# A change to a kernel

A Trainium2 kernel in Tile. Each change is traced through the code before it is run; then its result is given, and at the end why.

## The inputs

From the reference program:

~~~python
D_MODEL = 1024
BATCH = 1
SEQ = 512
DEPTH = 1
DEC_BATCH = 8
DEC_SEQ = 16
PAST_LEN = 1024
CHUNK = 64
N_MEM = 256
EPS = 1e-6
A_HEADS = 8
A_HEAD_DIM = 64
A_WIDTH = A_HEADS * A_HEAD_DIM
A_PAST_CHUNKS = 8
A_WINDOW = A_PAST_CHUNKS * CHUNK
A_BAND = A_WINDOW + CHUNK
A_MAX_REL = 128
A_N_REL = 2 * A_MAX_REL + 1
B_HEADS = 4
B_HEAD_DIM = 128
B_WIDTH = B_HEADS * B_HEAD_DIM
B_CONV = 4
C_HEADS = 16
C_HEAD_DIM = 64
C_INNER = C_HEADS * C_HEAD_DIM
C_GROUPS = 2
C_STATE = 128
C_XBC = C_INNER + 2 * C_GROUPS * C_STATE
C_CONV = 4
X_HEADS = 4
X_HEAD_DIM = D_MODEL // X_HEADS
D_FF = 2816
F_CONV = 3
IN_SPLITS = (3 * A_WIDTH, 3 * B_WIDTH, B_HEADS, B_HEADS, B_WIDTH, C_INNER, C_XBC, C_HEADS, 3 * D_MODEL)
N_IN = 3 * A_WIDTH + 3 * B_WIDTH + 2 * B_HEADS + B_WIDTH + C_INNER + C_XBC + C_HEADS + 3 * D_MODEL
kernel_name = 'hybrid_chunk_stream_encoder_step'
~~~

The reference program's inputs, by name, type and shape:

~~~text
x_prompt: float32 [1, 512, 1024]
x_sample: float32 [8, 16, 1024]
cache_attn_k: float32 [1, 8, 512, 8, 64]
cache_attn_v: float32 [1, 8, 512, 8, 64]
state_b_conv: float32 [1, 8, 3, 1536]
state_b_rec: float32 [1, 8, 4, 128, 128]
state_c_conv: float32 [1, 8, 3, 1536]
state_c_ssm: float32 [1, 8, 16, 64, 128]
state_ffn_conv: float32 [1, 8, 2, 2816]
cache_mem_k: float32 [1, 8, 256, 4, 256]
cache_mem_v: float32 [1, 8, 256, 4, 256]
mem_prompt: float32 [1, 256, 1024]
norm_mix: float32 [1, 1024]
w_in: float32 [1, 1024, 9240]
a_rel_bias: float32 [1, 257, 8]
b_conv_w: float32 [1, 4, 1536]
b_a_log: float32 [1, 4]
b_dt_bias: float32 [1, 4]
b_norm: float32 [1, 128]
c_conv_w: float32 [1, 4, 1536]
c_conv_b: float32 [1, 1536]
c_dt_bias: float32 [1, 16]
c_a_log: float32 [1, 16]
c_d: float32 [1, 16]
c_norm: float32 [1, 1024]
w_br_a: float32 [1, 512, 1024]
w_br_b: float32 [1, 512, 1024]
w_br_c: float32 [1, 1024, 1024]
w_out: float32 [1, 1024, 1024]
norm_x: float32 [1, 1024]
norm_mem: float32 [1, 1024]
wx_q: float32 [1, 1024, 1024]
wx_k: float32 [1, 1024, 1024]
wx_v: float32 [1, 1024, 1024]
wx_o: float32 [1, 1024, 1024]
norm_ffn: float32 [1, 1024]
w_up: float32 [1, 1024, 5632]
f_conv_w: float32 [1, 3, 2816]
f_conv_b: float32 [1, 2816]
w_down: float32 [1, 2816, 1024]
norm_final: float32 [1024]
~~~

## The kernel

This version passes the check below. Parts that the changes do not touch are left out, as marked.

~~~python
from contextlib import ExitStack
import concourse.bass as bass
import concourse.tile as tile
from concourse import mybir
from concourse.masks import make_identity
F32 = mybir.dt.float32
F32R = mybir.dt.float32r
I32 = mybir.dt.int32
AF = mybir.ActivationFunctionType
ALU = mybir.AluOpType
AX = mybir.AxisListType
PSUM = bass.MemoryType.PSUM
DRAM = bass.MemoryType.DRAM
P = 128
D = 1024
NK = 8
NT = 5
TOK = 640
HALF = 320
FF = 2816
NFF = 22
EPS = 1e-6
NEG = -3.0e38
FA, FS, FB, FC, FP, FX = 0.3, 0.85, 1.0, 1.8, 1.2, 0.5
NGA, NGB, NGC = 5, 2, 5
FN, FR = 2.5, 1.8
FBS, FCP, FCS = 1.2, 1.5, 1.5
NWS = 1
LS, LC, LX = 3, 3, 3
SEQ = (0, 1, 2, 4, 3)
LQ = 1
SKA = 3
MAGIC = float(0x5F3759DF)
NU = 41
NQ = 16
NW = 6
NS = 18
class Enc:
    def __init__(self, ctx, tc, I, O):
        self.tc, self.nc, self.I, self.O = tc, tc.nc, I, O
        e = ctx.enter_context
        self.cst = e(tc.tile_pool(name="cst", bufs=1))
        self.xp4 = e(tc.tile_pool(name="xp4", bufs=4))
        self.up = e(tc.tile_pool(name="up", bufs=NU))
        self.wp = e(tc.tile_pool(name="wp", bufs=NW))
        self.qp = e(tc.tile_pool(name="qp", bufs=NQ))
        self.xpp = e(tc.tile_pool(name="xpp", bufs=2))
        self.sm = e(tc.tile_pool(name="sm", bufs=NS))
        self.ps = e(tc.tile_pool(name="ps", bufs=2, space=PSUM))
        self.dr = e(tc.tile_pool(name="dr", bufs=1, space=DRAM))
        self.n = 0
        self.units, self.posts, self.ended, self.done, self.credit = [], [], [], set(), 0.0
    def nm(self, s):
        self.n += 1
        return f"{s}{self.n}"
    def U(self, s, dt=F32, shape=(P, TOK)):
        return self.up.tile(list(shape), dt, name=self.nm(s), tag="U")
    def Q(self, s):
        return self.qp.tile([P, P], F32, name=self.nm(s), tag="Q")
    def SM(self, s, shape, dt=F32):
        return self.sm.tile(list(shape), dt, name=self.nm(s), tag="sm")
    def C(self, s, shape, dt=F32):
        return self.cst.tile(list(shape), dt, name=s, tag=s)
    def PD(self, s):
        return self.ps.tile([P, 2, 512], F32, name=self.nm(s), tag="D", bufs=2)
    def PP(self, s):
        return self.ps.tile([P, 512], F32, name=self.nm(s), tag="P", bufs=4)
    def add(self, name, gen, after=()):
        self.units.append((name, gen, set(after)))
    def tick(self):
        self.posts = [p for p in self.posts if next(p[1], self) is not self]
        for name in [n for n in self.ended if all(p[0] != n for p in self.posts)]:
            self.ended.remove(name)
            self.done.add(name)
    def post(self, gen):
        if gen is not None and next(gen, self) is not self:
            self.posts.append((self.units[0][0] if self.units else None, gen))
    def step(self):
        if not self.units or not self.units[0][2] <= self.done:
            return None
        name, gen, _ = self.units[0]
        for us in gen:
            return us
        self.units.pop(0)
        if any(p[0] == name for p in self.posts):
            self.ended.append(name)
        else:
            self.done.add(name)
        return 0.0
    def pump(self, us):
        self.credit += us
        while self.credit > 0:
            c = self.step()
            if c is None:
                self.credit = 0.0
                break
            self.credit -= c
    def need(self, *names):
        for name in names:
            while name not in self.done:
                if self.step() is None:
                    assert name in self.ended, name
                    self.tick()
    def drive(self, gen, k=1.0):
        for us in gen:
            self.pump(us * k)
# ... lines 107 to 120 left out
    def fmj(self, wk, X, post, m=P, c=0, nm="fm", split=False):
# ... lines 122 to 124 left out
        X = X() if callable(X) else X
# ... lines 126 to 141 left out
        def part(pair, ps, ks):
            for j, t in enumerate(pair):
                for k in ks:
                    wh, wl = wk[k]
                    xh, xl = X[k]
                    s = slice((t - t0) * P, (t - t0 + 1) * P)
                    for p, (a, b) in enumerate(((xh, wh), (xl, wh), (xh, wl))):
                        self.mm(ps[:, j, :256], a[:, s], b,
                                start=(k == 0 and p == 0), stop=(k == n - 1 and p == 2))
                    if k % 2:
                        yield 0.64
# ... lines 153 to 167 left out
    def load2(self, out, in_):
        self.nc.sync.dma_start(out, in_)
    def mm(self, out, lhsT, rhs, start=True, stop=True):
        self.nc.tensor.matmul(out, lhsT=lhsT, rhs=rhs, start=start, stop=stop)
    def tr(self, out, in_):
        b = in_.base_partition() if callable(in_.base_partition) else in_.base_partition
        k = in_.shape[0]
        self.nc.tensor.transpose(out, in_, self.ident[b:b + k, b:b + k])
    def tt(self, out, a, b, op, eng=None):
        return (eng or self.nc.vector).tensor_tensor(out, a, b, op=op)
    def stt(self, out, a, s, b, op0, op1):
        self.nc.vector.scalar_tensor_tensor(out, a, s, b, op0=op0, op1=op1)
    def act(self, out, in_, f=AF.Copy, **kw):
        self.nc.scalar.activation(out, in_, f, **kw)
    def load(self, out, in_):
        return self.nc.sync.dma_start(out, in_)
    def store(self, out, in_):
        self.nc.scalar.dma_start(out, in_)
    def split(self, h, l, x, eng=None):
        self.act(h, x)
        self.tt(l, x, h.bitcast(F32), ALU.subtract, eng)
    def rsqrt(self, v_in, scale, eps, post=1.0):
        nc, n = self.nc, v_in.shape[1]
        v = self.SM("v", [P, n])
        yi = self.SM("yi", [P, n], I32)
        t = self.SM("t", [P, n])
        nc.vector.tensor_scalar(v, v_in, scale, eps, op0=ALU.mult, op1=ALU.add)
# ... lines 195 to 205 left out
        return y
    def sumsq(self, x, acc):
        n = x.shape[1]
        junk = self.Q("junk") if n <= P else self.U("junk", shape=(P, n))
        self.act(junk[:, :n], x, AF.Square, accum_out=acc)
    def weights(self, w, c0, width, k0, nk, engs=None, loose=False):
        per = 8 * P // width
        out = []
        for a in range(0, nk, per):
            n = min(per, nk - a)
            out += self.split_w(self.raw(w, c0, width, k0 + a, n), n, width, engs, loose)
        return out
    def raw(self, w, c0, width, k0, n):
        raw = self.wp.tile([P, 8 * P // width, width], F32, name=self.nm("raw"), tag="raw", bufs=2)
        src = w[k0 * P:(k0 + n) * P, c0:c0 + width]
        self.last_raw = self.load(raw[:, :n, :], src.rearrange("(k p) c -> p k c", p=P))
        return raw
    def split_w(self, raw, n, width, engs=None, loose=False):
        out = []
        half = raw.shape[1] // 2
        for b in range(0, n, half):
            m = min(half, n - b)
            h, l = ((self.U("w" + a, F32R, (P, half, width)) if loose else
                     self.wp.tile([P, half, width], F32R, name=self.nm("w" + a), tag="w" + a)) for a in "hl")
# ... lines 230 to 237 left out
    def ones(self, name):
        t = self.C(name, [P, P])
        self.nc.gpsimd.memset(t, 1.0)
        return t
    def keep(self, t, pattern, base, cm):
        v = t
        if len(pattern) == 2:
            v = t.rearrange("p (a b) -> p a b", b=pattern[1][1])
        self.nc.gpsimd.affine_select(out=v, in_=v, pattern=pattern, compare_op=ALU.is_ge, fill=0.0,
                                     base=base, channel_multiplier=cm)
    def block(self, t, b):
        self.keep(t, [[-b, P // b], [0, b]], 0, 1)
        self.keep(t, [[b, P // b], [0, b]], b - 1, -1)
# ... lines 251 to 292 left out
    def loads(self):
        I = self.I
# ... lines 295 to 323 left out
    def params(self):
        nc = self.nc
        self.vec = []
        for j, n in enumerate(self.nrows):
            ps = self.PP("vps")
            self.tr(ps[:, :n], self.rows.pop(0)[:n, :])
            o = self.C(f"vec{j}", [P, n])
            self.act(o, ps[:, :n], scale=0.5)
            self.vec.append(o)
        self.nega = self.C("nega", [P, 20])
        self.act(self.nega, self.hp[:, 20:40], AF.Exp)
        nc.vector.tensor_single_scalar(self.nega, self.nega, -1.0, op=ALU.mult)
    def vc(self, name, i):
        j, r = self.vcol[name]
        return self.vec[j][:, r + i:r + i + 1]
    def conv_states(self):
        self.cstate = {}
        while self.cs:
            key, nf, rows, f0, n, t = self.cs.pop(0)
            if f0 == 0:
                self.cstate[key] = self.C(f"st_{key}", [P, nf, rows])
            ps = self.PP("csp")
            for j in range(n):
                self.tr(ps[:, j * rows:(j + 1) * rows], t[:rows, j * P:(j + 1) * P])
            self.act(self.cstate[key][:, f0:f0 + n, :], ps[:, :n * rows].rearrange("p (a b) -> p a b", b=rows))
    def rel_table(self):
        self.relt = self.dr.tile([P, 8, 384], F32, name="relt")
        t = self.U("rel", shape=(8, 384))
        self.load(t[:, 127:384], self.I["a_rel_rev"])
        self.nc.vector.tensor_copy(t[:, 0:127], t[:, 127:128].broadcast_to([8, 127]))
        self.store(self.relt.rearrange("q h c -> h q c"), t.unsqueeze(1).broadcast_to([8, P, 384]))
    def rel_ap(self, h, nq, c0, n):
        return bass.AP(tensor=self.relt.tensor, offset=self.relt.offset + h * 384 + 127 + c0,
                       ap=[[8 * 384 - 1, nq], [1, n]])
    def grow(self, g):
        out = []
        for j in range(2):
            t = self.U("grow", shape=(P, 512))
            self.load(t, g[j * 512:(j + 1) * 512].partition_broadcast(P))
            out.append(t)
        return out
    def XT(self, nm):
        t = [[self.xp4.tile([P, 4, TOK], F32R, name=self.nm(nm + a), tag="X", bufs=4) for _ in range(2)] for a in "hl"]
        return t, [(t[0][k // 4][:, k % 4, :], t[1][k // 4][:, k % 4, :]) for k in range(NK)]
    def token_norm(self, xs):
        nc, n = self.nc, len(xs)
        ss = self.SM("ss", [P, 2, n])
        for i, x in enumerate(xs):
            for j in range(2):
                self.sumsq(x[j][:, :512], ss[:, j, i:i + 1])
        return self.inv_rms(ss)
    def inv_rms(self, ss):
# ... lines 376 to 389 left out
        for _ in range(3):
            self.tt(t, y, w, ALU.mult)
            self.tt(t, t, y, ALU.mult)
            self.stt(y, t, 1.5, y, ALU.add, ALU.mult)
        return y
    def norm_tile(self, x, r, g):
        for j in range(2):
            xn = self.U("xn", shape=(P, 512))
            self.stt(xn, x[j][:, :512], r, g[j], ALU.mult, ALU.mult)
            ps = self.PP("nps")
            for i in range(4):
                self.tr(ps[:, i * P:(i + 1) * P], xn[:, i * P:(i + 1) * P])
            yield j, ps.rearrange("p (a b) -> p a b", b=P)
    def norm_T(self, x, gain, to, groups=((0, 1), (2, 3), (4,))):
        (H, L), _ = to
        r = None
        for tiles, nxt in zip(groups, groups[1:] + (None,)):
            r = r or self.token_norm([x[t] for t in tiles])
            yield FR
            rn = self.token_norm([x[t] for t in nxt]) if nxt else None
            for i, t in enumerate(tiles):
                s = slice(t * P, (t + 1) * P)
                for j, ps in self.norm_tile(x[t], r[:, i:i + 1], gain):
                    self.act(H[j][:, :, s], ps)
                    self.tt(L[j][:, :, s], ps, H[j][:, :, s].bitcast(F32), ALU.subtract)
                    yield FR
            r = rn
    def load_x(self, t):
        src = self.I["x_prompt"][0, t * P:(t + 1) * P] if t < 4 else \
            self.I["x_sample"].rearrange("b s d -> (b s) d")
        out = []
        for j in range(2):
            x = self.U("x", shape=(P, 512))
            self.load(x, src[:, j * 512:(j + 1) * 512])
            out.append(x)
        return out
    def conv(self, ps, key, f, hist, taps, bias, lt):
        nc = self.nc
        step = hist + 16
        base = hist + 512
        xp = self.xpp.tile([P, 688], F32, name=self.nm("xp"), tag="xp")
        nc.gpsimd.memset(xp[:, :hist], 0.0)
        smp = xp[:, base:base + 8 * step].rearrange("p (b c) -> p b c", c=step)
        nc.vector.tensor_copy(smp[:, :, :hist], self.cstate[key][:, f, :].rearrange("p (b c) -> p b c", c=hist))
        self.act(xp[:, hist:hist + HALF], ps[:, 0, :HALF])
        self.act(xp[:, hist + HALF:base], ps[:, 1, :192])
        self.act(smp[:, :, hist:], ps[:, 1, 192:HALF].rearrange("p (b c) -> p b c", c=16))
        t, i, nb = lt
        nc.gpsimd.tensor_copy(t[:, i * hist:(i + 1) * hist], xp[:, 512:512 + hist])
        nc.gpsimd.tensor_copy(
            t[:, (nb + 8 * i) * hist:(nb + 8 * i + 8) * hist].rearrange("p (b c) -> p b c", c=hist),
            xp[:, 512 + step:512 + 9 * step].rearrange("p (b c) -> p b c", c=step)[:, :, :hist])
        n = base + 8 * step - hist
        acc = self.xpp.tile([P, 688], F32, name=self.nm("xc"), tag="xc")
        if bias is None:
            nc.vector.tensor_scalar(acc[:, :n], xp[:, :n], taps[0], None, op0=ALU.mult)
        else:
            nc.vector.tensor_scalar(acc[:, :n], xp[:, :n], taps[0], bias, op0=ALU.mult, op1=ALU.add)
        for i in range(1, hist + 1):
            self.stt(acc[:, :n], xp[:, i:i + n], taps[i], acc[:, :n], ALU.mult, ALU.add)
        return acc[:, :512], acc[:, base:base + 8 * step].rearrange("p (b c) -> p b c", c=step)[:, :, :16]
    def silu_conv(self, ps, key, f, hist, taps, bias, lt, nm):
        ap, as_ = self.conv(ps, key, f, hist, taps, bias, lt)
        o = self.U(nm)
        os = o[:, 512:].rearrange("p (b c) -> p b c", c=16)
        self.act(o[:, :512], ap, AF.Tanh)
        self.act(os, as_, AF.Tanh)
        self.stt(o[:, :512], o[:, :512], 1.0, ap, ALU.add, ALU.mult)
        self.stt(os, os, 1.0, as_, ALU.add, ALU.mult)
        return o
    def store_conv(self, lt, cols, hist, op, os):
        t, _, nb = lt
        pt = self.PP("cst")
        n = 9 * hist * nb
        (self.tr if n > 64 else lambda o, x: self.mm(o, x, self.ident))(pt[:n, :P], t[:, :n])
        o = self.Q("cso")
        self.act(o[:n, :], pt[:n, :P])
        s = os[0].rearrange("b i c -> (b i) c")
        for i, c in enumerate(cols):
            self.store(op[0, 0, :, c:c + P], o[i * hist:(i + 1) * hist, :])
            self.store(s[:, c:c + P], o[(nb + 8 * i) * hist:(nb + 8 * i + 8) * hist, :])
    def decays(self, X):
        nc = self.nc
        w = self.I["w_in"][0]
        raw = self.wp.tile([P, 8, 32], F32, name="rawd", tag="raw", bufs=2)
# ... lines 475 to 487 left out
        self.tick()
        sb = self.U("dsb")
        self.act(sb.rearrange("p (a b) -> p a b", a=2), ps[:, :, :HALF])
        self.post(self.decays_post(sb))
    def decays_post(self, sb):
        nc = self.nc
        yield
        raw_ = self.Q("draw")[:, :5 * 24].rearrange("p (a b) -> p a b", b=24)
        p1, p2 = self.tr5(lambda t: sb[:, t * P:(t + 1) * P])
        for o, p in ((raw_[:, 0:4, :], p1), (raw_[:, 4:5, :], p2[:, :P])):
            nc.vector.tensor_reduce(o, p.rearrange("p (t j c) -> p t c j", j=4, c=32)[:, :, 0:24, :], axis=AX.X, op=ALU.add)
        self.beta = self.C("beta", [P, NT, 4])
        self.act(self.beta, raw_[:, :, 0:4], AF.Tanh, scale=0.5)
        nc.vector.tensor_scalar(self.beta, self.beta, 0.5, 0.5, op0=ALU.mult, op1=ALU.add)
        x = self.Q("spx")[:, :5 * 20].rearrange("p (a b) -> p a b", b=20)
        bc = self.hp[:, 0:20].unsqueeze(1).broadcast_to([P, NT, 20])
        self.tt(x, raw_[:, :, 4:24], bc, ALU.add)
        e = self.Q("spe")[:, :5 * 20].rearrange("p (a b) -> p a b", b=20)
        self.stt(e, x, -1.0, x, ALU.mult, ALU.max)
        self.act(e, e, AF.Exp, scale=-1.0)
        s = self.Q("sps")[:, :5 * 20].rearrange("p (a b) -> p a b", b=20)
        nc.vector.tensor_single_scalar(s, e, 2.0, op=ALU.add)
# ... lines 510 to 515 left out
        for k in range(7, 0, -1):
            self.stt(p, p, 1.0 / (2 * k + 1), s2, ALU.add, ALU.mult)
        self.stt(p, p, 1.0, s, ALU.add, ALU.mult)
        nc.vector.tensor_single_scalar(x, x, 0.0, op=ALU.max)
        self.sp = self.C("sp", [P, NT, 20])
        self.stt(self.sp, p, 2.0, x, ALU.mult, ALU.add)
        self.g = self.C("g", [P, NT, 20])
        self.tt(self.g, self.sp, self.nega.unsqueeze(1).broadcast_to([P, NT, 20]), ALU.mult)
        yield
        yield
        pc = self.PP("pcum")
        gp = self.g[:, 0:4, :].rearrange("p a b -> p (a b)")
        gs = self.g[:, 4, :]
        self.mm(pc[:, 0:80], self.mi, gp)
        self.mm(pc[:, 80:100], self.mi_s, gs)
        self.mm(pc[:, 100:180], self.ms, gp)
        self.mm(pc[:, 180:200], self.ms_s, gs)
        self.mm(pc[:, 200:280], self.one, gp)
        gb = self.C("gb", [P, 8, 4])
        self.tt(gb, self.blkc.unsqueeze(2).broadcast_to([P, 8, 4]),
                gs[:, 0:4].unsqueeze(1).broadcast_to([P, 8, 4]), ALU.mult)
        self.mm(pc[:, 280:312], self.one, gb.rearrange("p a b -> p (a b)"))
        ex = self.C("dex", [P, 312])
        self.act(ex, pc[:, :312], AF.Exp)
        self.gc = self.C("gc", [P, NT, 20])
        nc.vector.tensor_copy(self.gc, pc[:, 0:100].rearrange("p (a b) -> p a b", b=20))
        self.egc = ex[:, 0:100].rearrange("p (a b) -> p a b", b=20)
        self.erem = ex[:, 100:200].rearrange("p (a b) -> p a b", b=20)
        self.etot = ex[:, 200:280].rearrange("p (a b) -> p a b", b=20)
        self.etot_s = ex[:, 280:312].rearrange("p (a b) -> p a b", b=4)
        self.negc = self.C("negc", [P, NT, 4])
        nc.vector.tensor_single_scalar(self.negc, self.egc[:, :, 0:4], -1.0, op=ALU.mult)
        self.kdsc = self.C("kdsc", [P, NT, 4])
        self.tt(self.kdsc, self.erem[:, :, 0:4], self.beta, ALU.mult)
        self.dt = self.sp[:, :, 4:20]
        yield
        p1 = self.PP("gct")
        self.tr(p1[:20 * NT, :P], self.gc.rearrange("p a b -> p (a b)"))
        self.act(sb[:20 * NT, :P], p1[:20 * NT, :P])
        self.gcd = self.dr.tile([NT, 20, P], F32, name="gcd")
        self.store(self.gcd.rearrange("t h c -> (t h) c"), sb[:20 * NT, :P])
    def decay(self, out, t, h, eng=None):
        c = self.gc[:, t, h:h + 1]
        (eng or self.nc.vector).tensor_scalar(out, out, c, c, op0=ALU.min, op1=ALU.subtract)
    def tr5(self, src, cols=None):
        p1, p2 = self.PP("t5a"), self.PP("t5b")
        for t in range(4):
            self.tr(p1[:, t * P:(t + 1) * P], src(t))
        self.tr(p2[:, :P], src(4))
        return p1, p2
    def gdn_dense(self, h, X):
        nc = self.nc
        w = self.I["w_in"][0]
        bc3 = lambda ap, n: ap.unsqueeze(2).broadcast_to([P, n, P])
        r5 = lambda t: t.rearrange("p (a b) -> p a b", b=P)
        res = self.RB[h] = {}
        lt = self.Q("lt")
        def post(kind):
            f = kind * 4 + h
            def run(ps):
                c = self.silu_conv(ps, "b", f, 3, [self.vc("bcw", i * 12 + f) for i in range(4)], None,
                                   (lt, kind, 3), "bc")
# ... lines 578 to 595 left out
                if kind == 0:
                    r = self.rsqrt(ss, 1.0, EPS)
                    sc = res["sc"] = self.SM("bsc", [P, 5, NT])
                    rq, rk = r[:, :NT], r[:, NT:]
                    self.stt(sc[:, 0, :], ss[:, NT:], EPS, rk, ALU.add, ALU.mult)
                    self.tt(sc[:, 1, :], rk, rk, ALU.mult)
                    self.tt(sc[:, 2, :], sc[:, 1, :], self.kdsc[:, :, h], ALU.mult)
                    self.tt(sc[:, 1, :], sc[:, 1, :], self.beta[:, :, h], ALU.mult)
                    nc.vector.tensor_single_scalar(sc[:, 3, :], rq, P ** -0.5, op=ALU.mult)
                    self.stt(sc[:, 4, :], rq, 1.0 / P ** 2, rq, ALU.mult, ALU.mult)
                if kind < 2:
                    return
                self.store_conv((lt, 0, 3), [j * 512 + h * P for j in range(3)], 3,
                                self.O["b_conv_prompt"], self.O["b_conv_sample"])
                sc = res["sc"]
                self.tt(r5(res["kd"]), r5(res["kd"]), bc3(sc[:, 2, :], NT), ALU.mult, nc.gpsimd)
                o = res["v"] = self.U("btm")
                self.tt(r5(o[:, :512]), r5(p1), bc3(sc[:, 0, 0:4], 4), ALU.mult)
                nc.vector.tensor_scalar(o[:, 512:], p2[:, :P], sc[:, 0, 4:5], None, op0=ALU.mult)
            return run
        def gate(ps):
            gs = self.U("gs")
            gv = gs.rearrange("p (a b) -> p a b", a=2)
            self.act(gv, ps[:, :, :HALF], AF.Tanh, scale=0.5)
            self.stt(gv, gv, 1.0, ps[:, :, :HALF], ALU.add, ALU.mult)
            res["gs"] = gs
        for kind in (1, 0, 2):
            f = kind * 4 + h
            yield from self.fmj(lambda: self.weights(w, 1536 + f * P, P, 0, NK), X, post(kind), nm="bps")
        yield from self.fmj(lambda: self.weights(w, 3080 + h * P, P, 0, NK), X, gate, nm="gps")
    def gdn_solve(self, h):
        nc = self.nc
        R = self.RB[h]
        gp = nc.vector
        r5 = lambda t: t.rearrange("p (a b) -> p a b", b=P)
        b4 = lambda m: m.unsqueeze(1).broadcast_to([P, 4, P])
        b5 = lambda m: m.unsqueeze(1).broadcast_to([P, NT, P])
        kT, qT, kqs = R["k"], R["q"], R["kqs"]
        qS = kqs[:, :, 1, :]
        t5 = lambda x, t: x[:, t * P:(t + 1) * P]
        kx = lambda t: t5(kT, t)
        qx = lambda t: t5(qT, t) if t < 4 else qS
        db = self.U("db")
        self.load(r5(db), self.gcd[:, h, :].partition_broadcast(P))
        yield FBS
        for t in range(NT):
            self.decay(t5(db, t), t, h)
        self.act(db, db, AF.Exp)
        yield FBS
        self.tt(r5(db), r5(db), R["sc"][:, 1, :].unsqueeze(2).broadcast_to([P, NT, P]), ALU.mult, gp)
        ai = self.U("ai")
        self.tt(r5(ai[:, :512]), r5(db[:, :512]), b4(self.mi), ALU.mult, gp)
        self.tt(ai[:, 512:], db[:, 512:], self.mi_s, ALU.mult, gp)
        def pair(lf, rf):
            p1, p2 = self.PP("pa"), self.PP("pb")
            for t in range(4):
                self.mm(t5(p1, t), lf(t), rf(t))
            self.mm(p2[:, :P], lf(4), rf(4))
            return p1, p2
        um = self.U("um")
        p1, p2 = pair(kx, kx)
        yield FBS
        self.tt(um[:, :512], p1, db[:, :512], ALU.mult)
        self.tt(um[:, 512:], p2[:, :P], db[:, 512:], ALU.mult)
        mt = ai
        p1, p2 = pair(kx, qx)
        yield FBS
        self.tt(mt[:, :512], p1, ai[:, :512], ALU.mult)
        self.tt(mt[:, 512:], p2[:, :P], ai[:, 512:], ALU.mult)
        dn = lambda m, n: m.unsqueeze(1).broadcast_to([P, n, 32])
        pk = self.U("pk", shape=(P, 4, NT, 32))
        Y, L, E, F = (pk[:, i] for i in range(4))
        for b in range(4):
            r = slice(32 * b, 32 * b + 32)
            (nc.vector.tensor_copy if b % 2 else self.act)(Y[r], r5(um)[r, :, 32 * b:32 * b + 32])
        nc.vector.transpose(L.rearrange("p a b -> p (a b)"), Y.rearrange("p a b -> p (a b)"))
        self.tt(E, Y, dn(self.lvl[0], NT), ALU.mult)
        self.tt(E, E, dn(self.idc, NT), ALU.add)
        Lf = self.U("L", shape=(P, 512))
        p1 = self.PP("t5a")
        for t in range(4):
            self.tr(t5(p1, t), t5(um, t))
        self.act(Lf, p1)
        def blocks(lf, rf, n):
            p = self.PP("pl")[:, :n * 32].rearrange("p (a b) -> p a b", b=32)
            for t in range(n):
                for b in range(4):
                    r = slice(32 * b, 32 * b + 32)
                    self.mm(p[r, t, :], lf[r, t, :], rf[r, t, :])
            return p
        yield FBS
        for i in range(1, 5):
            n = NT if i < 4 else 4
            nc.vector.transpose(F[:, :n].rearrange("p a b -> p (a b)"), E[:, :n].rearrange("p a b -> p (a b)"))
            self.tt(Y[:, :n], blocks(L, E, n), dn(self.lvl[i], n), ALU.mult)
            yield FBS / 2
            self.tt(E[:, :n], E[:, :n], blocks(F, Y, n), ALU.subtract)
            yield FBS / 2
        Ef = um
        self.tt(Ef.rearrange("p (t b c) -> p t b c", b=4, c=32), E.unsqueeze(2).broadcast_to([P, NT, 4, 32]),
                self.blk32.rearrange("p (b c) -> p b c", c=32).unsqueeze(1).broadcast_to([P, NT, 4, 32]), ALU.mult, gp)
        nc.vector.transpose(F[:, :4].rearrange("p a b -> p (a b)"), E[:, :4].rearrange("p a b -> p (a b)"))
        for n in (32, 64):
            w = lambda x: x.rearrange("p (t c) -> p t c", c=n)
            if n == 64:
                pt = self.PP("t5a")
                for t in range(4):
                    self.tr(t5(pt, t), t5(Ef, t))
                F = self.U("F", shape=(64, 4, 64))
                self.act(F, r5(pt)[:64, :, :64])
                Y = self.U("Y", shape=(64, 4, 64))
            tops = range(0, P, 2 * n)
# ... lines 708 to 712 left out
            for c in tops:
                (nc.vector.tensor_copy if c else self.act)(Y[c:c + n, :4], p1[c:c + n])
            yield FBS
            p1 = w(self.PP("pl")[:, :4 * n])
            for c in tops:
# ... lines 718 to 726 left out
        E = Ef
        R["E"], R["mt"] = E, mt
    def gdn_run(self, h):
        nc, I, O = self.nc, self.I, self.O
        gp = nc.vector
        r5 = lambda t: t.rearrange("p (a b) -> p a b", b=P)
        R = self.RB[h]
        E, mt, kT, qT, kqs, kd, v = (R[i] for i in ("E", "mt", "k", "q", "kqs", "kd", "v"))
        t5 = lambda x, t: x[:, t * P:(t + 1) * P]
        kx = lambda t: t5(kT, t)
        qx = lambda t: t5(qT, t)
        sb = [self.U("sb", shape=(P, 4, P)) for _ in range(2)]
# ... lines 739 to 742 left out
        for t in range(NT):
# ... lines 744 to 787 left out
            else:
                for j in range(2):
# ... lines 790 to 792 left out
                    self.tt(wm, wt.unsqueeze(1).broadcast_to([P, 4, P]),
                            self.blkc[:, 4 * j:4 * j + 4].unsqueeze(2).broadcast_to([P, 4, P]), ALU.mult, gp)
                    pu = self.PP("pu")
                    self.mm(pu, t5(kd, 4), wm.rearrange("p a b -> p (a b)"))
                    self.tt(sb[j], sb[j], pu.rearrange("p (a b) -> p a b", b=P), ALU.add)
                    self.store(O["b_rec_sample"][0, 4 * j:4 * j + 4, h].rearrange("b k v -> k b v"), sb[j])
            yield FB
        ss = self.SM("oss", [P, NT])
        for t in range(NT):
            self.sumsq(t5(o, t), ss[:, t:t + 1])
        sc = R["sc"]
        self.tt(ss, ss, sc[:, 4, :], ALU.mult)
        r = self.rsqrt(ss, 1.0, EPS)
        self.tt(r, r, sc[:, 3, :], ALU.mult)
        yield FB
        self.tt(r5(o), r5(o), r.unsqueeze(2).broadcast_to([P, NT, P]), ALU.mult, gp)
        p1, p2 = self.tr5(lambda t: t5(o, t))
        y = self.U("y")
        bn = self.vc("bn", 0)
        self.stt(y[:, :512], p1, bn, R["gs"][:, :512], ALU.mult, ALU.mult)
        self.stt(y[:, 512:], p2[:, :P], bn, R["gs"][:, 512:], ALU.mult, ALU.mult)
        self.YB[h] = y
    def ssd_dense(self, g, X):
# ... lines 816 to 839 left out
    def ssd_pre(self, g, t):
        nc = self.nc
        R = self.RC[g]
        B, Cc = R["B"], R["C"]
        t5 = lambda x, t: x[:, t * P:(t + 1) * P]
        r64 = lambda t: t.rearrange("p (a b) -> p a b", b=64)
        r128 = lambda t: t.rearrange("p (a b) -> p a b", b=P)
        h0 = 8 * g
        b64 = lambda a: a.unsqueeze(2).broadcast_to([P, 8, 64])
        smp = t == 4
        mi = self.mi_s if smp else self.mi
        gp = self.nc.gpsimd
        S = R[t] = {}
        mts = S["mts"] = []
        for q in range(2):
            dx = self.U("dx", shape=(P, 4, P))
            self.load(dx, self.gcd[t, 4 + h0 + 4 * q:8 + h0 + 4 * q, :].partition_broadcast(P))
            mts.append(dx)
        pcb = self.PP("pcb")
        self.mm(pcb[:, :P], t5(B, t), t5(Cc, t))
        cbm = self.Q("cbm")
        self.tt(cbm, pcb[:, :P], mi, ALU.mult)
        px = self.PP("px")
        for i in range(4):
            self.tr(t5(px, i), t5(R["xs"][i], t))
        y = S["y"] = self.U("yc", shape=(P, 512))
        self.act(y, px)
        yield FCP
        for q, dx in enumerate(mts):
            for i in range(4):
                self.decay(dx[:, i, :], t, 4 + h0 + 4 * q + i)
            self.act(dx, dx, AF.Exp)
        xdt = S["xdt"] = self.U("xdt", shape=(P, 512))
        self.tt(r64(xdt), r64(y), b64(self.dt[:, t, h0:h0 + 8]), ALU.mult)
        self.tt(r64(y), r64(y), b64(self.hp[:, 40 + h0:48 + h0]), ALU.mult, gp)
        xd = S["xd"] = self.U("xd", shape=(P, 512))
        self.tt(r64(xd), r64(xdt), b64(self.erem[:, t, 4 + h0:12 + h0]), ALU.mult, gp)
        yield FCP
        for q, dx in enumerate(mts):
            self.tt(dx, dx, cbm.unsqueeze(1).broadcast_to([P, 4, P]), ALU.mult, nc.vector)
        if smp:
            xh, xl = self.U("xdh", F32R, (P, 512)), self.U("xdl", F32R, (P, 512))
            self.split(xh, xl, xd, gp)
            b3 = self.U("b3", F32R, (96, 4, P))
            pb = self.PP("pb3")
            for r in range(0, 96, 32):
                for q in range(4):
                    self.mm(pb[r:r + 32, q * P:(q + 1) * P], B[:, 512 + 32 * q:544 + 32 * q], self.ident)
            pbv = pb.rearrange("p (a b) -> p a b", b=P)
            self.act(b3, pbv[:96])
            self.tt(b3[32:64], pbv[32:64], b3[32:64].bitcast(F32), ALU.subtract)
            yield FCP
            xs, bs = S["xs"], S["bs"] = [], []
            for q in range(4):
                xs.append(self.U("xs3", F32R, (96, 512)))
                for r, x in ((0, xh), (32, xh), (64, xl)):
                    self.store(xs[q][r:r + 32, :].bitcast(F32), x[32 * q:32 * q + 32, :].bitcast(F32))
            for i in range(2):
                bs.append(self.U("bs3", F32R, (96, 2, 2, P)))
                self.tt(bs[i], b3[:, 2 * i:2 * i + 2, :].bitcast(F32).unsqueeze(2).broadcast_to([96, 2, 2, P]),
                        self.par[:96, :].unsqueeze(1).unsqueeze(3).broadcast_to([96, 2, 2, P]), ALU.mult, gp)
        yield FCP
    def ssd_run(self, g, t):
        nc, O = self.nc, self.O
        gp = nc.vector
        R = self.RC[g]
        S, Cc, Bt = R[t], R["C"], R["Bt"]
        t5 = lambda x, t: x[:, t * P:(t + 1) * P]
        r64 = lambda t: t.rearrange("p (a b) -> p a b", b=64)
        r128 = lambda t: t.rearrange("p (a b) -> p a b", b=P)
        h0 = 8 * g
        b64 = lambda a: a.unsqueeze(2).broadcast_to([P, 8, 64])
        y, xd, xdt, mts = S["y"], S["xd"], S["xdt"], S["mts"]
        py = self.PP("py")
        for i in range(8):
            self.mm(py[:, i * 64:(i + 1) * 64], mts[i // 4][:, i % 4, :], xdt[:, i * 64:(i + 1) * 64])
        self.tt(y, y, py, ALU.add)
        yield FC
        eg = self.egc[:, t, 4 + h0:12 + h0]
        if t == 4:
            yield from self.ssd_sample(g, Cc, S["xs"], S["bs"], y, eg)
        else:
            hst = R.get("h")
            if t > 0:
                po = self.PP("pyo")
                self.mm(po, t5(Cc, t), hst)
                yo = self.U("yo", shape=(P, 512))
                self.tt(r64(yo), r64(po), b64(eg), ALU.mult)
                self.tt(y, y, yo, ALU.add, nc.gpsimd)
            pst = self.PP("pst")
            self.mm(pst, t5(Bt, t), xd)
            hn = self.U("hst", shape=(P, 512))
            if t == 0:
                self.act(hn, pst)
            else:
                self.tt(r64(hn), r64(hst), b64(self.etot[:, t, 4 + h0:12 + h0]), ALU.mult, gp)
                self.tt(hn, hn, pst, ALU.add)
            R["h"] = hn
            yield FC
        if t == 3:
            pf = self.PP("pf")
            for i in range(4):
                self.tr(t5(pf, i), t5(R["h"], i))
            hf = self.U("hf", shape=(P, 512))
            self.act(hf, pf)
            self.store(O["c_ssm_prompt"][0, 0, h0:h0 + 8].rearrange("(i a) p n -> (a p) i n", a=2), r128(hf))
        self.ys[g][t] = y
    def ssd_sample(self, g, Cc, xs, bs, y, eg):
        nc, I, O = self.nc, self.I, self.O
        gp = nc.vector
        h0 = 8 * g
        r64 = lambda t: t.rearrange("p (a b) -> p a b", b=64)
        b64 = lambda a: a.unsqueeze(2).broadcast_to([P, 8, 64])
        ep = self.PP("ep")
        gr = self.U("gr", shape=(P, 8, 64))
# ... lines 955 to 966 left out
        def fetch(q):
            scs.append([self.U("sc", shape=(P, 4, P)) for _ in range(2)])
            for j in range(2):
                self.load2(scs[-1][j], src[:, 2 * q + j])
# ... lines 971 to 1011 left out
            def cb(pair, ps):
                n = len(pair)
                zt = self.U("zt", shape=(P, 2, 256))
                self.act(zt[:, :n, :], ps[:, :n, :256], AF.Tanh, scale=0.5)
                self.stt(zt[:, :n, :], zt[:, :n, :], 1.0, ps[:, :n, :256], ALU.add, ALU.mult)
                for j, t in enumerate(pair):
                    yv = ys[t][:, q * 256:(q + 1) * 256]
                    self.tt(yv, yv, zt[:, j, :], ALU.mult)
                    self.act(zt[:, j, :], yv, AF.Square, accum_out=self.css[:, 2 * g + q, t:t + 1])
# ... lines 1021 to 1047 left out
    def gates(self, X, gcol, tgs, mts):
        w = self.I["w_in"][0]
        for mt in mts:
            def run(ps):
                tg = tgs[mt] = self.U("tg")
                self.act(tg.rearrange("p (a b) -> p a b", a=2), ps[:, :, :HALF], AF.Tanh, scale=0.5)
            yield from self.fmj(lambda: self.weights(w, gcol + mt * P, P, 0, NK), X, run, nm="gps")
    def branch(self, X, Y, wbr, gcol, tgs, first):
        ahead = max(len(tgs), 1)
        yield from self.gates(X, gcol, tgs, range(len(tgs), ahead))
        Y = Y()
# ... lines 1059 to 1061 left out
            def run(ps):
                tg = tgs.pop(mt)
                tv = tg.rearrange("p (a b) -> p a b", a=2)
                self.stt(tv, tv, 1.0, ps[:, :, :HALF], ALU.add, ALU.mult)
                if first:
                    self.m.append(tg)
                else:
                    self.tt(self.m[mt], self.m[mt], tg, ALU.add)
# ... lines 1070 to 1076 left out
    def halves(self, ys):
        out = []
        for y in ys:
            h, l = self.U("yh", F32R), self.U("yl", F32R)
            self.split(h, l, y)
            out.append((h, l))
        return out
    def attn_v(self, X, wks):
        O = self.O
        V = self.V = [self.U("V", shape=(P, 512)) for _ in range(NT)]
        for pair in ((0, 1), (2, 3), (4,)):
            for c in range(2):
                def cb(pair, ps):
                    for j, t in enumerate(pair):
                        self.act(V[t][:, c * 256:(c + 1) * 256], ps[:, j, :256])
                yield from self.tmj(lambda: wks[c], X, cb, tiles=pair)
            for t in pair:
                self.store(O["attn_v_prompt"][0, 0].rearrange("s h d -> s (h d)")[t * P:(t + 1) * P] if t < 4 else
                           O["attn_v_sample"][0].rearrange("b s h d -> (b s) (h d)"), V[t])
# ... lines 1096 to 1126 left out
    def softmax(self, e, n, negm, mask=None):
        nc = self.nc
        ss = self.SM("esum", [P, 1])
        self.act(e, e, AF.Exp, bias=negm, accum_out=ss)
        rs = self.SM("ers", [P, 1])
        nc.vector.reciprocal(rs, ss)
        nc.vector.tensor_scalar(e, e, rs, None, op0=ALU.mult)
    def prompt_bias(self, p):
        nc = self.nc
        out = []
        for h in range(2):
            b = self.U("bias", shape=(P, 512))
            self.load(b[:, 256:], self.rel_ap(2 * p + h, P, 0, 256))
            nc.gpsimd.tensor_copy(b[:, 0:256], b[:, 256:257].broadcast_to([P, 256]))
            nc.vector.memset(b[0:64, 448:512], NEG)
            out.append(b)
        return out
    def attn_prompt(self):
        nc = self.nc
        V = self.V
# ... lines 1147 to 1180 left out
        bias, pend = {0: self.bias0}, []
# ... lines 1182 to 1286 left out
    def add_proj(self, w, X, x, k0=0, nk=NK, nm="ap", tiles=range(NT), t0=0, engs=None, cols=range(4), last=None,
                 late=False):
        for c in cols:
            def cb(pair, ps):
                for j, t in enumerate(pair):
                    xv = x[t][c // 2][:, (c % 2) * 256:(c % 2) * 256 + 256]
                    self.tt(xv, xv, ps[:, j, :256], ALU.add)
            wk = self.weights(w, c * 256, 256, k0, nk, engs)
            yield from self.tmj(lambda: wk, X, cb, tiles=tiles, nm=nm, t0=t0, late=late and c == cols[0])
            if last:
                yield from self.tmj(lambda: wk, last, cb, tiles=(4,), nm=nm, t0=4)
            del wk
    def mem_norm(self):
        g = self.grow(self.I["norm_mem"][0])
        T = [[self.U("mT" + a, F32R, (P, 2, 256)) for _ in range(4)] for a in "hl"]
# ... lines 1302 to 1315 left out
    def mem_kv(self):
        I, O = self.I, self.O
        res = []
        for name, w in (("mem_k_prompt", I["wx_k"][0]), ("mem_v_prompt", I["wx_v"][0])):
            T = [[self.U("mkv", shape=(P, 512)) for _ in range(2)] for _ in range(2)]
# ... lines 1321 to 1323 left out
                def cb(pair, ps):
                    for j, t in enumerate(pair):
                        self.act(T[t][c // 2][:, (c % 2) * 256:(c % 2) * 256 + 256], ps[:, j, :256])
                        if c % 2:
                            x = T[t][c // 2]
                            self.store(dst[t * P:(t + 1) * P, (c // 2) * 512:(c // 2 + 1) * 512], x)
                            if name == "mem_v_prompt":
                                T[t][c // 2] = [self.U("mv", F32R, (P, 512)) for _ in range(2)]
                                self.split(*T[t][c // 2], x, self.nc.gpsimd)
# ... lines 1333 to 1335 left out
            if len(res) == 1:
                K = T
# ... lines 1338 to 1394 left out
    def cross_sample(self, b, q, OX, S):
# ... lines 1396 to 1401 left out
        R = {}
        def fetch(b):
            K = S["K", b] = []
            for kt in range(2):
                k = [self.U("xck", shape=(P, 512)) for _ in range(2)]
                for i in range(2):
                    self.load2(k[i], ck[b, kt][:, i * 512:(i + 1) * 512])
                K.append(k)
        def scores():
            if b == 0:
                fetch(0)
            K = S["K", b]
# ... lines 1414 to 1480 left out
    def ffn(self, x, X):
        I, O = self.I, self.O
        wu, wd = I["w_up"][0], I["w_down"][0]
        lt = None
        for f0, n in ((0, 8), (8, 8), (16, 6)):
            H = []
# ... lines 1487 to 1491 left out
                def gate(ps, f=f, lt=lt, nb=nb, s=s):
                    s.append(self.silu_conv(ps, "f", f, 2, [self.vc("fcw", i * NFF + f) for i in range(3)],
                                            self.vc("fcb", f), (lt, f % 4, nb), "fs"))
                    yield
                    if f % 4 == nb - 1:
                        self.store_conv((lt, 0, nb), [(f - f % 4 + i) * P for i in range(nb)], 2,
                                        O["ffn_conv_prompt"], O["ffn_conv_sample"])
                def up(ps, s=s):
                    t = s[0]
                    sv = t.rearrange("p (a b) -> p a b", a=2)
                    self.tt(sv, sv, ps[:, :, :HALF], ALU.mult)
                    h, l = self.U("hh", F32R), self.U("hl", F32R)
                    self.split(h, l, t)
                    H.append((h, l))
# ... lines 1506 to 1523 left out
                def cb(pair, ps):
                    for j, t in enumerate(pair):
                        xv = x[t][1][:, c * 256:(c + 1) * 256]
                        self.tt(xv, xv, ps[:, j, :256], ALU.add)
                        self.sumsq(xv, ss[:, 1 + c, t:t + 1])
# ... lines 1529 to 1536 left out
    def run(self):
        I = self.I
# ... lines 1539 to 1547 left out
        X = self.XT("xT")
# ... lines 1549 to 1554 left out
        X = X[1]
# ... lines 1556 to 1615 left out
        Y = []
# ... lines 1617 to 1619 left out
        M = []
# ... lines 1621 to 1631 left out
        _, X = to
        self.need("MK")
        q, qs = [], []
        def q_dense(f):
            def run(ps):
                h, l = self.U("xqh", F32R), self.U("xql", F32R)
                hv, lv = (t.rearrange("p (a b) -> p a b", a=2) for t in (h, l))
                if f % 4 == 0:
                    qs.append(self.U("xqs", shape=(P, 4, P)))
                self.act(hv, ps[:, :, :HALF], scale=0.0625)
                self.act(qs[-1][:, f % 4, :], ps[:, 1, HALF - P:HALF], scale=0.0625)
                self.stt(lv, ps[:, :, :HALF], 0.0625, hv.bitcast(F32), ALU.mult, ALU.subtract)
                q.append((h, l))
            yield from self.fmj(lambda: self.weights(I["wx_q"][0], f * P, P, 0, NK), X, run, nm="qps")
        for f in range(NK):
            self.add(f"q{f}", q_dense(f))
        _, OX = self.XT("ox")
        OS = [[self.U("os" + a, F32R, (P, 4, P)) for _ in range(2)] for a in "hl"]
        OS = [(OS[0][k // 4][:, k % 4, :], OS[1][k // 4][:, k % 4, :]) for k in range(NK)]
        S = {}
# ... lines 1652 to 1674 left out
        _, X = to
# ... lines 1676 to 1679 left out
_INS = ['x_prompt', 'x_sample', 'cache_attn_k', 'cache_attn_v', 'state_b_conv', 'state_b_rec', 'state_c_conv',
# ... lines 1681 to 1684 left out
_OUTS = [
# ... lines 1686 to 1696 left out
def build(tc, I, O):
    with ExitStack() as ctx:
        Enc(ctx, tc, I, O).run()
def kernel(**inputs):
# ... lines 1701 to 1709 left out
    for name in _INS:
        a = _np.ascontiguousarray(inputs[name])
        arrays[f"in_{name}_dram"] = a
        I[name] = nc.dram_tensor(f"in_{name}_dram", a.shape, _mybir.dt.from_np(a.dtype), kind="ExternalInput").ap()
    for i, (name, shape) in enumerate(_OUTS):
        O[name] = nc.dram_tensor(f"out_{i}_dram", shape, F32, kind="ExternalOutput").ap()
# ... lines 1716 to 1720 left out
~~~

## The check

Each version is built for the chip and then run in the instruction-level simulator with its race detector on. The run must end, and the outputs must be finite and agree with the reference within bounds. A version can fail by a data race, a semaphore race, a deadlock, NaN or inf, wrong values, a read of memory that it has not written, or a refusal by the build. The simulator fills memory that was never written with NaN and refuses most reads of bytes that still belong to an earlier tile. Tile gives a tile its slot at its first write; tiles of one tag take their slots in the order in which the code first writes them, while other ready work may be reordered; a deadlock over slots is found when the kernel is built.

## Change 1, to the kernel above

~~~diff
--- before.py
+++ after.py
@@ -21,10 +21,10 @@
 NFF = 22
 EPS = 1e-6
 NEG = -3.0e38
-FA, FS, FB, FC, FP, FX = 0.3, 0.85, 1.0, 1.8, 1.2, 0.5
-NGA, NGB, NGC = 5, 2, 5
-FN, FR = 2.5, 1.8
-FBS, FCP, FCS = 1.2, 1.5, 1.5
+FA, FS, FB, FC, FP, FX = 0.3, 0.85, 0.95, 1.8, 1.2, 0.5
+NGA, NGB, NGC = 5, 3, 5
+FN, FR = 3, 1.8
+FBS, FCP, FCS = 1.4, 0.9, 1.5
 NWS = 1
 LS, LC, LX = 3, 3, 3
 SEQ = (0, 1, 2, 4, 3)
@@ -34,7 +34,7 @@
 NU = 41
 NQ = 16
 NW = 6
-NS = 18
+NS = 17
 class Enc:
     def __init__(self, ctx, tc, I, O):
         self.tc, self.nc, self.I, self.O = tc, tc.nc, I, O
@@ -427,7 +427,7 @@
         nc = self.nc
         step = hist + 16
         base = hist + 512
-        xp = self.xpp.tile([P, 688], F32, name=self.nm("xp"), tag="xp")
+        xp = self.xpp.tile([P, 684], F32, name=self.nm("xp"), tag="xp")
         nc.gpsimd.memset(xp[:, :hist], 0.0)
         smp = xp[:, base:base + 8 * step].rearrange("p (b c) -> p b c", c=step)
         nc.vector.tensor_copy(smp[:, :, :hist], self.cstate[key][:, f, :].rearrange("p (b c) -> p b c", c=hist))
@@ -440,7 +440,7 @@
             t[:, (nb + 8 * i) * hist:(nb + 8 * i + 8) * hist].rearrange("p (b c) -> p b c", c=hist),
             xp[:, 512 + step:512 + 9 * step].rearrange("p (b c) -> p b c", c=step)[:, :, :hist])
         n = base + 8 * step - hist
-        acc = self.xpp.tile([P, 688], F32, name=self.nm("xc"), tag="xc")
+        acc = self.xpp.tile([P, 684], F32, name=self.nm("xc"), tag="xc")
         if bias is None:
             nc.vector.tensor_scalar(acc[:, :n], xp[:, :n], taps[0], None, op0=ALU.mult)
         else:
@@ -537,8 +537,9 @@
         self.mm(pc[:, 280:312], self.one, gb.rearrange("p a b -> p (a b)"))
         ex = self.C("dex", [P, 312])
         self.act(ex, pc[:, :312], AF.Exp)
-        self.gc = self.C("gc", [P, NT, 20])
-        nc.vector.tensor_copy(self.gc, pc[:, 0:100].rearrange("p (a b) -> p a b", b=20))
+        self.gc, self.ngc = self.C("gc", [P, NT, 20]), self.C("ngc", [P, NT, 20])
+        for o, f in ((self.gc, 1.0), (self.ngc, -1.0)):
+            nc.vector.tensor_single_scalar(o, pc[:, 0:100].rearrange("p (a b) -> p a b", b=20), f, op=ALU.mult)
         self.egc = ex[:, 0:100].rearrange("p (a b) -> p a b", b=20)
         self.erem = ex[:, 100:200].rearrange("p (a b) -> p a b", b=20)
         self.etot = ex[:, 200:280].rearrange("p (a b) -> p a b", b=20)
@@ -554,9 +555,13 @@
         self.act(sb[:20 * NT, :P], p1[:20 * NT, :P])
         self.gcd = self.dr.tile([NT, 20, P], F32, name="gcd")
         self.store(self.gcd.rearrange("t h c -> (t h) c"), sb[:20 * NT, :P])
-    def decay(self, out, t, h, eng=None):
-        c = self.gc[:, t, h:h + 1]
-        (eng or self.nc.vector).tensor_scalar(out, out, c, c, op0=ALU.min, op1=ALU.subtract)
+    def decay(self, out, ts, hs, eng=None):
+        n = out.shape[1]
+        c = self.gc[:, ts, hs]
+        self.tt(out, out, c.unsqueeze(2).broadcast_to([P, n, P]), ALU.min, eng)
+        for i in range(n):
+            t, h = (ts.start + i, hs) if isinstance(ts, slice) else (ts, hs.start + i)
+            self.act(out[:, i, :], out[:, i, :], AF.Exp, bias=self.ngc[:, t, h:h + 1])
     def tr5(self, src, cols=None):
         p1, p2 = self.PP("t5a"), self.PP("t5b")
         for t in range(4):
@@ -638,9 +643,7 @@
         db = self.U("db")
         self.load(r5(db), self.gcd[:, h, :].partition_broadcast(P))
         yield FBS
-        for t in range(NT):
-            self.decay(t5(db, t), t, h)
-        self.act(db, db, AF.Exp)
+        self.decay(r5(db), slice(0, NT), h, None)
         yield FBS
         self.tt(r5(db), r5(db), R["sc"][:, 1, :].unsqueeze(2).broadcast_to([P, NT, P]), ALU.mult, gp)
         ai = self.U("ai")
@@ -866,9 +869,7 @@
         self.act(y, px)
         yield FCP
         for q, dx in enumerate(mts):
-            for i in range(4):
-                self.decay(dx[:, i, :], t, 4 + h0 + 4 * q + i)
-            self.act(dx, dx, AF.Exp)
+            self.decay(dx, t, slice(4 + h0 + 4 * q, 8 + h0 + 4 * q))
         xdt = S["xdt"] = self.U("xdt", shape=(P, 512))
         self.tt(r64(xdt), r64(y), b64(self.dt[:, t, h0:h0 + 8]), ALU.mult)
         self.tt(r64(y), r64(y), b64(self.hp[:, 40 + h0:48 + h0]), ALU.mult, gp)
~~~

### Trace

**Step 1. The hunks.**
- Hunk 1: `FB` 1.0→0.95, `NGB` 2→3, `FN` 2.5→3, `FBS` 1.2→1.4, `FCP` 1.5→0.9. These are values yielded by generators and counts used in the interleaving of traced work.
- Hunk 2: `NS` 18→17, the `bufs` of pool `sm`, tag "sm".
- Hunks 3 and 4: `xp` and `acc` (tags "xp", "xc", pool `xpp`) shrink from 688 to 684 columns.
- Hunk 5: new constant tile `ngc` [128,5,20]. `gc` and `ngc` are written by `tensor_single_scalar` from PSUM tile `pc`, columns 0:100.
- Hunk 6: `decay` becomes one `tensor_tensor` min against a broadcast of `gc`, then n Exp activations with bias from `ngc`.
- Hunk 7: `gdn_solve` calls `decay` once on `r5(db)` [128,5,128]; its own Exp goes.
- Hunk 8: `ssd_pre` calls `decay` once per `dx` [128,4,128]; its own Exp goes.

**Step 2. Do 684 columns hold every slice in `conv`?** The printed callers use hist=3 (`gdn_dense`) and hist=2 (`ffn`). The call in `ssd_dense` is left out; `C_CONV = 4` in the reference gives hist=3.
- hist=3: step=19, base=515. `smp` spans 515:667. `xp[:, 512 + step:512 + 9 * step]` is 531:683. n=515+152−3=664, and the last tap reads `xp[:, 3:667]`. The returned view of `acc` ends at 664.
- hist=2: step=18, base=514. `smp` ends at 658 and the widest slice is 530:674.

The largest end is 683, inside 684. The widest slice is cut to `[:, :, :hist]`, so its last block reads 531+7·19=664 up to 667, all written through `smp`. No access leaves the tile and none reads unwritten columns.

**Step 3. Who writes `ngc`, and is the instruction legal?** `pc[:, 0:80]` and `pc[:, 80:100]` are written by the first two matmuls of `decays_post`. Each new instruction has one PSUM tensor input and an immediate, on VectorE, and writes SBUF. The Trainium skill, "PSUM — Partial Sum Buffer", allows a VectorE instruction one tensor input from PSUM. It also warns that a ScalarE read and a VectorE read of one bank and quadrant collide.

`self.act(ex, pc[:, :312], AF.Exp)` reads the same bank. Both new reads are ordinary traced instructions on the tile `pc`, outside any critical section. Tile serializes same-bank pairs of two engines within one tensor, so the second VectorE read is covered like the first.

`gc` = pc·1.0 is exact, and so is `ngc` = pc·(−1.0). Both cover all 5×20 columns. They are written before the third `yield` of `decays_post`, while `self.gcd` is created after it. Both callers of `decay` load from `self.gcd` first, so `ngc` has its writer traced before any read.

**Step 4. `decay` in `gdn_solve`.** `out` = `r5(db)`, shape [128,5,128], n=5. `c = self.gc[:, slice(0,5), h]` is [128,5] with element step 20. After `unsqueeze(2)` and the broadcast it is [128,5,128] with steps (20, 0). Shapes match, both inputs are in SBUF and both start at partition 0, so the different-quadrant hang does not apply. `eng` is None, so `tt` picks `nc.vector`.

The loop takes the slice branch:
- i=0: t=0, bias `ngc[:, 0, h:h+1]`, columns 0:128 of `db`.
- i=2: t=2, columns 256:384.
- i=4: t=4, columns 512:640.

The old code used `gc[:, t, h:h+1]` on `t5(db, t)`, the same pairing. `db` is loaded from `gcd[:, h, :]`, ordered by t, and all 640 columns are written by that load.

**Step 5. `decay` in `ssd_pre`.** `out` = `dx`, [128,4,128], n=4, `ts` an integer. For g=0, q=0 the slice is 4:8; for g=1, q=1 (h0=8) it is 16:20, which ends at the 20 columns of `gc`. `c` is [128,4] with step 1.

The else branch gives h = hs.start+i: 4,5,6,7 on the first call and 16..19 on the last. This equals the old `4 + h0 + 4 * q + i` and matches the load `gcd[t, 4 + h0 + 4 * q:8 + h0 + 4 * q, :]`. Whichever t in 0..4 is passed, the index stays in range.

**Step 6. Are the values the same?** Old: exp(min(x,c) − c). New: min(x,c), then the activation. The Trainium skill, "ScalarE: Activation LUTs", states the result as func(scale·in + bias), with a [128,1] pointer allowed as bias and one rounding for the affine part. With scale 1 and bias −c this is the same rounded difference. The argument stays ≤ 0, so Exp cannot overflow. The bias is fp32 in SBUF, one value per partition.

**Step 7. Ordering and neighbours.** The chain is DMA load → VectorE min in place → ScalarE Exp in place per slice → VectorE multiply (`r5(db)` by `sc[:, 1, :]`, or `dx` by `cbm`). Every link goes through a pool tile and is traced in that order. The removed instructions carried no hand-written wait, and no semaphore is named in the diff.

The Exp slices are disjoint, so neighbouring ScalarE instructions do not read each other's output. The function is still Exp, so no new table set enters. `decay` allocates no pool tile, so tags "U", "Q" and "P" see no new demand from it.

**Step 8. Space.** Per partition, `ngc` adds 400 B. The `xpp` tiles lose 16 B on each of 2 tags × 2 bufs before padding. One "sm" slot goes, at least the 100 B of `bsc` [128,5,5]. Net growth is a few hundred bytes at most.

The total cannot be formed, since constants in `masks`, `levels` and `loads` are left out. The small trims suggest a tight budget, but the printed lines show no overflow.

**Step 9. Can 17 "sm" slots, with the new pacing, deadlock?** Long-lived "sm" tiles in the printed lines are `bsc`, one per head from `gdn_dense` to the end of `gdn_run`, at most 4. Short-lived ones:
- `rsqrt` takes 3 printed tiles, plus the caller's `ss`.
- `norm_T` keeps `r` and `rn` across yields.
- `softmax` takes 2 per call.

One of each at once gives about 4+4+2+2 = 12, below 17. The true peak depends on how many attention calls are open together.

`NGB` and `FN` are used only in lines left out (`run`, `c_norm`). `FB`, `FBS` and `FCP` change only the credit given to `pump`, whose `step` still refuses a unit until `self.units[0][2] <= self.done`. So data dependencies between units hold. The order of first writes in the "U" ring of 41 and the "sm" ring can shift, and whether a cycle forms is decided in lines not printed.

**Step 10. Weighing.** The rewritten `decay` is index-for-index and value-for-value equal to the old one. The narrower `conv` tiles leave one spare column. No fault is certain on the printed lines. Two remain possible at build time: a slot deadlock from `NS = 17` with `NGB = 3`, then a lack of SBUF space.

The riskiest new access is the bias read of `ngc`, closed by the `tensor_single_scalar` loop that fills it before `gcd` exists. The forecast is a pass, with a slot deadlock as the main remaining risk.

Verdict before the run: it passes the check (chance of passing: 66 in 100).

### Result

The version passed the check.

## Why change 1 passed

A near version produced NaN or inf:

~~~text
NonfiniteError: dt.float32@dx1718_9132_set+384:[[512, 128], [1, 128]]_acted has 2 nonfinite elements, 0.01220703125%
~~~

From that version to this one (the hunks that bear on the fault; 5 others are left out):

~~~diff
--- before.py
+++ after.py
@@ -538,6 +538,7 @@
         ex = self.C("dex", [P, 312])
         self.act(ex, pc[:, :312], AF.Exp)
-        self.ngc = self.C("ngc", [P, NT, 20])
-        nc.vector.tensor_single_scalar(self.ngc, pc[:, 0:100].rearrange("p (a b) -> p a b", b=20), -1.0, op=ALU.mult)
+        self.gc, self.ngc = self.C("gc", [P, NT, 20]), self.C("ngc", [P, NT, 20])
+        for o, f in ((self.gc, 1.0), (self.ngc, -1.0)):
+            nc.vector.tensor_single_scalar(o, pc[:, 0:100].rearrange("p (a b) -> p a b", b=20), f, op=ALU.mult)
         self.egc = ex[:, 0:100].rearrange("p (a b) -> p a b", b=20)
         self.erem = ex[:, 100:200].rearrange("p (a b) -> p a b", b=20)
@@ -551,10 +552,15 @@
         yield
         p1 = self.PP("gct")
-        self.tr(p1[:20 * NT, :P], self.ngc.rearrange("p a b -> p (a b)"))
-        self.act(sb[:20 * NT, :P], p1[:20 * NT, :P], scale=-1.0)
+        self.tr(p1[:20 * NT, :P], self.gc.rearrange("p a b -> p (a b)"))
+        self.act(sb[:20 * NT, :P], p1[:20 * NT, :P])
         self.gcd = self.dr.tile([NT, 20, P], F32, name="gcd")
         self.store(self.gcd.rearrange("t h c -> (t h) c"), sb[:20 * NT, :P])
-    def decay(self, out, t, h):
-        self.act(out, out, AF.Exp, bias=self.ngc[:, t, h:h + 1])
+    def decay(self, out, ts, hs, eng=None):
+        n = out.shape[1]
+        c = self.gc[:, ts, hs]
+        self.tt(out, out, c.unsqueeze(2).broadcast_to([P, n, P]), ALU.min, eng)
+        for i in range(n):
+            t, h = (ts.start + i, hs) if isinstance(ts, slice) else (ts, hs.start + i)
+            self.act(out[:, i, :], out[:, i, :], AF.Exp, bias=self.ngc[:, t, h:h + 1])
     def tr5(self, src, cols=None):
         p1, p2 = self.PP("t5a"), self.PP("t5b")
@@ -638,8 +644,7 @@
         self.load(r5(db), self.gcd[:, h, :].partition_broadcast(P))
         yield FBS
-        for t in range(NT):
-            self.decay(t5(db, t), t, h)
+        self.decay(r5(db), slice(0, NT), h, None)
         yield FBS
-        self.stt(r5(db), r5(db), 1.0, R["sc"][:, 1, :].unsqueeze(2).broadcast_to([P, NT, P]), ALU.min, ALU.mult)
+        self.tt(r5(db), r5(db), R["sc"][:, 1, :].unsqueeze(2).broadcast_to([P, NT, P]), ALU.mult, gp)
         ai = self.U("ai")
         self.tt(r5(ai[:, :512]), r5(db[:, :512]), b4(self.mi), ALU.mult, gp)
@@ -874,5 +878,5 @@
         yield FCP
         for q, dx in enumerate(mts):
-            self.stt(dx, dx, 1.0, cbm.unsqueeze(1).broadcast_to([P, 4, P]), ALU.min, ALU.mult)
+            self.tt(dx, dx, cbm.unsqueeze(1).broadcast_to([P, 4, P]), ALU.mult, nc.vector)
         if smp:
             xh, xl = self.U("xdh", F32R, (P, 512)), self.U("xdl", F32R, (P, 512))
~~~

The risk lay in moving the subtraction into the Exp bias. The rule comes from the code: clamp before Exp. `self.tt(out, out, c.unsqueeze(2).broadcast_to([P, n, P]), ALU.min, eng)` caps each element at `gc`. The bias from `ngc` is the exact negative of the same `pc[:, 0:100]` value, so the argument min(x,c) − c is at most 0. The original kernel had the same guard in `op0=ALU.min, op1=ALU.subtract`.

The near version ran `self.act(out, out, AF.Exp, bias=self.ngc[:, t, h:h + 1])` on unclamped x − c. It clamped only afterwards, in `self.stt(dx, dx, 1.0, ..., ALU.min, ALU.mult)`. `gc` is a matmul sum of `self.g`, the product of `self.sp` and the negative `nega`. So x − c is positive wherever the column's sum exceeds the partition's.

The message names a `dx` tile at offset 384 with row step 512, which is `dx[:, 3, :]`, as an activation result. Two elements of 128×128 = 16384 are 0.0122%. It says only "nonfinite"; overflow to +inf is the likely form. The `db` path had the same late clamp.

The stop on an intermediate value comes from the checker's message. Whether the later min against 1.0 would repair the value on the chip is not run.

The trace in hindsight. The forecast was right. Step 6 decided it: "The argument stays ≤ 0, so Exp cannot overflow." Step 10 ranked the bias read of `ngc` as riskiest; the near run points instead to the min before Exp.

Step 3 is false in "written before the third `yield`": `gc` and `ngc` are written after the third printed `yield` and before the fourth. `self.gcd` follows the fourth, so the ordering conclusion stands.

Step 2 took hist=3 for the left-out `ssd_dense` from the reference. Step 8 could not form the space total. The 12 slots of step 9 were an estimate over left-out lines. The pass settles both open doubts: no slot deadlock with `NS = 17`, and the space fits.

To carry over. When a clamp and subtract ahead of an Exp are split so that the subtraction becomes the activation's bias, check that the clamp still runs before the Exp and against the same value the bias negates. A clamp or mask after the Exp can leave nonfinite intermediates, which the check reports.
